# A change to a kernel

A Trainium2 kernel in raw Bass. Each change is traced through the code before it is run; then its result is given, and at the end why.

## The inputs

From the reference program:

~~~python
D_MODEL = 1024
BATCH = 1
SEQ = 512
DEPTH = 2
DEC_BATCH = 1
DEC_SEQ = 64
PAST_LEN = 512
CHUNK = 64
Q_BLOCK = 128
EPS = 1e-6
F32 = jnp.float32
RW_HEADS = 8
RW_HEAD_DIM = 64
RW_WIDTH = RW_HEADS * RW_HEAD_DIM
RW_DECAY_LORA = 64
RW_ICLR_LORA = 64
RW_GATE_LORA = 128
RW_SPLITS = (RW_WIDTH, RW_WIDTH, RW_WIDTH, RW_DECAY_LORA, RW_ICLR_LORA, RW_GATE_LORA)
RW_COLS = sum(RW_SPLITS)
RW_GN_EPS = 64e-5
SA_HEADS = 8
SA_KV_HEADS = 2
SA_HEAD_DIM = 64
SA_WIDTH = SA_HEADS * SA_HEAD_DIM
IDX_HEADS = 4
IDX_DIM = 64
TOPK_MAX = 256
ROPE_THETA = 500000.0
ROPE_DIM = SA_HEAD_DIM // 4
INDEX_SCALE = (IDX_DIM ** -0.5) * (IDX_HEADS ** -0.5)
SA_SPLITS = (SA_WIDTH, SA_KV_HEADS * SA_HEAD_DIM, SA_KV_HEADS * SA_HEAD_DIM, IDX_HEADS * IDX_DIM, IDX_DIM, IDX_HEADS)
SA_COLS = sum(SA_SPLITS)
RET_HEADS = 4
RET_HEAD_DIM = 128
RET_WIDTH = RET_HEADS * RET_HEAD_DIM
RET_ROPE_BASE = 10000.0
RET_COLS = 4 * RET_WIDTH
N_BRANCH = 3
GATE_COLS = N_BRANCH * D_MODEL
def setup_inputs(seed: int = 0) -> dict:
    key = jax.random.key(seed)
    ks = iter(jax.random.split(key, 32))
    nrm = lambda shape, scale: jax.random.normal(next(ks), shape, F32) * scale
    D = D_MODEL
    return {
        'x_prompt': nrm((BATCH, SEQ, D), 1.0),
        'x_sample': nrm((DEC_BATCH, DEC_SEQ, D), 1.0),
        'cache_dsa_k': nrm((DEPTH, DEC_BATCH, PAST_LEN, SA_KV_HEADS, SA_HEAD_DIM), 1.0),
        'cache_dsa_v': nrm((DEPTH, DEC_BATCH, PAST_LEN, SA_KV_HEADS, SA_HEAD_DIM), 1.0),
        'cache_dsa_ik': nrm((DEPTH, DEC_BATCH, PAST_LEN, IDX_DIM), 1.0),
        'state_rwkv': nrm((DEPTH, DEC_BATCH, RW_HEADS, RW_HEAD_DIM, RW_HEAD_DIM), 1.0),
        'state_rwkv_shift': nrm((DEPTH, DEC_BATCH, RW_COLS), 1.0),
        'state_ret': nrm((DEPTH, DEC_BATCH, RET_HEADS, RET_HEAD_DIM, RET_HEAD_DIM), 1.0),
        'norm1_g': 1.0 + nrm((DEPTH, D), 0.05),
        'w_in': nrm((DEPTH, D, IN_COLS), D ** -0.5),
        'rwkv_mu': jax.random.uniform(next(ks), (DEPTH, RW_COLS), F32),
        'rwkv_w0': nrm((DEPTH, RW_WIDTH), 0.5),
        'rwkv_w2': nrm((DEPTH, RW_DECAY_LORA, RW_WIDTH), 0.5 * RW_DECAY_LORA ** -0.5),
        'rwkv_a0': nrm((DEPTH, RW_WIDTH), 0.1),
        'rwkv_a2': nrm((DEPTH, RW_ICLR_LORA, RW_WIDTH), 0.5 * RW_ICLR_LORA ** -0.5),
        'rwkv_g2': nrm((DEPTH, RW_GATE_LORA, RW_WIDTH), RW_GATE_LORA ** -0.5),
        'rwkv_k_k': 0.85 + nrm((DEPTH, RW_WIDTH), 0.1),
        'rwkv_k_a': 1.0 + nrm((DEPTH, RW_WIDTH), 0.1),
        'rwkv_r_k': nrm((DEPTH, RW_HEADS, RW_HEAD_DIM), 0.1),
        'rwkv_lnx_g': 1.0 + nrm((DEPTH, RW_WIDTH), 0.05),
        'w_br_rwkv': nrm((DEPTH, RW_WIDTH, D), RW_WIDTH ** -0.5),
        'w_br_dsa': nrm((DEPTH, SA_WIDTH, D), SA_WIDTH ** -0.5),
        'w_br_ret': nrm((DEPTH, RET_WIDTH, D), RET_WIDTH ** -0.5),
        'w_o': nrm((DEPTH, D, D), D ** -0.5),
        'norm2_g': 1.0 + nrm((DEPTH, D), 0.05),
        'w_up': nrm((DEPTH, D, D_FF), D ** -0.5),
        'w_down': nrm((DEPTH, D_FF, D), D_FF ** -0.5),
        'final_norm_g': 1.0 + nrm((D,), 0.05),
    }
def setup_inputs(seed=0):
    import zlib
    import numpy as np
    out = dict(_drawn_inputs(seed))
    spreads = {}
    factors = {'rwkv_lnx_g': 2.915}
    for name, (base, spread) in spreads.items():
        noise = np.random.default_rng([zlib.crc32(name.encode()), seed]).standard_normal(out[name].shape)
        drawn = base * np.exp(spread * noise) if base else spread * noise
        out[name] = __import__('jax').numpy.asarray(drawn.astype(out[name].dtype))
    for name, factor in factors.items():
        out[name] = (out[name] * factor).astype(out[name].dtype)
    return out
~~~

## The kernel

This version passes the check below. Parts that the changes do not touch are left out, as marked.

~~~python
from contextlib import ExitStack
import numpy as np
import concourse.bass as bass
from concourse import mybir
F32 = mybir.dt.float32
F32R = mybir.dt.float32r
ALU = mybir.AluOpType
ACT = mybir.ActivationFunctionType
EXP_LN = "natural_log_exp_and_others"
P = 128
DEPTH = 2
D = 1024
KT = D // P
TP, TS = 512, 64
T = TP + TS
# ... lines 16 to 30 left out
FF = 4
N_RET, N_SA, N_RW, N_GATE = 16, 9, 14, 24
T_RET = 0
# ... lines 34 to 38 left out
T_WO = T_BR + 12
T_MLP = T_WO + KT
NT = T_MLP + FF * 2 * KT
RAW, SPLIT = 4, 2
assert NT % RAW == 0 and NT % SPLIT == 0
U_BR = T_BR
U_WO = U_BR + 24
U_MLP = U_WO + KT
NU = U_MLP + FF * 2 * KT
# ... lines 48 to 53 left out
FILL_STEP = ((3, 2), (3, 3), (3, 2), (2, 2), (0, 0))
# ... lines 55 to 69 left out
def fill_range(b, h, part):
    first = 8 * sum(map(sum, FILL_STEP[:b])) + h * sum(FILL_STEP[b]) + (FILL_STEP[b][0] if part else 0)
    return first, first + FILL_STEP[b][part]
# ... lines 73 to 76 left out
def done(first, end):
    return range(first // KT, end // KT)
def done_halves(first, end):
    return range(first // (KT // 2), end // (KT // 2))
PARAMS = {}
for _name, _n in (("g1", 8), ("g2", 8), ("mu", 14), ("w0", 4), ("a0", 4), ("k_k", 4), ("k_a", 4),
# ... lines 83 to 96 left out
def free_before(u, layer, back=0):
    same = [w for w in range(NU) if w != T_SPARE and buffer_of(w) == buffer_of(u)]
    return layer * len(same) + (sum(1 for w in same if w < u) + START + back)
def used_after(t, layer, half=0):
    return layer * (2 * NT) + (2 * t + (1 if half == 1 else 2))
def layer_of(t, l):
    return t[bass.ds(l, 1), :, :].rearrange("a p n -> p (a n)")
def build(nc, dr, outs):
    with ExitStack() as ctx:
        def sb(name, shape, dt=F32):
            return ctx.enter_context(nc.sbuf_tensor(name, shape, dt))
        def sem(name):
            return ctx.enter_context(nc.semaphore(name))
        x = sb("x", [P, KT, T])
        act_hi = sb("act_hi", [P, KT, T], F32R)
        act_lo = sb("act_lo", [P, KT, T], F32R)
        w_raw = sb("w_raw", [P, RAW, 1024])
        w_hi = sb("w_hi", [P, SPLIT, 1024], F32R)
        w_lo = sb("w_lo", [P, SPLIT, 1024], F32R)
        y_mix = sb("y_mix", [P, 8, T])
        ysa = y_mix[:, 0:4, :]
        yret = y_mix[:, 4:8, :]
        cst = sb("cst", [P, 5 * P])
        ident, ones, blk, rot_sa, rot_ret = (cst[:, P * i:P * i + P] for i in range(5))
        masks = sb("masks", [P, NMASK, C])
        small = sb("small", [P, 16])
        par = sb("par", [P, 80])
        mu_own = sb("mu_own", [P, 16])
        region_a = sb("region_a", [P, 4 * TX + 12])
        n_root = sb("n_root", [P, T])
# ... lines 127 to 134 stand in the diff
                self.at = 0
            def __call__(self, *shape):
                n = int(np.prod(shape))
                assert self.at + n <= WORDS_B, (self.at, n)
                v = region_b[:, self.at:self.at + n]
                self.at += n
# ... lines 141 to 145 left out
        n_sq = ra[:, 0:2 * T].rearrange("p (a b) -> p a b", b=T)
        n_sum = ra[:, 2 * T:3 * T]
        n_rs = n_root[:, :]
# ... lines 149 to 210 left out
                for t in (y_mix[:, :, :], x[:, :, :])]
        cp = Carve()
        cp.at = w_at
        p_sq, p_rs, p_rk, p_bv, p_y = (cp(2, TX) for _ in range(5))
        gate_in = ysa[:, 0:3, :]
        merged = yret[:, 0:2, :]
# ... lines 217 to 224 stand in the diff
        turned = [bank[1], bank[3]]
        gate_dram = nc.dram_tensor("gate_scratch", (N_GATE, P, T), F32, kind="Internal").ap()
        x_dram = nc.dram_tensor("x_scratch", (P, KT, T), F32, kind="Internal").ap()
        y_dram = nc.dram_tensor("y_scratch", (P, KT, T), F32, kind="Internal").ap()
        R5, C9 = 5, NC
# ... lines 230 to 239 left out
        w_high, w_split, w_used = sem("w_high"), sem("w_split"), sem("w_used")
        dense_free = [sem("dense_free0"), sem("dense_free1")]
        sq_ready, sq_summed, ssq_ready, rs_ready = sem("sq_ready"), sem("sq_summed"), sem("ssq_ready"), sem("rs_ready")
# ... lines 243 to 273 left out
        both = lambda *names: [name + str(p) for name in names for p in (0, 1)]
# ... lines 275 to 279 left out
        mlp_relu, mlp_sq, mlp_act, mlp_split, fin = (
            sem("mlp_relu"), sem("mlp_sq"), sem("mlp_act"), sem("mlp_split"), sem("fin"))
        waited_pe, waited_dve, waited_pool = sem("waited_pe"), sem("waited_dve"), sem("waited_pool")
        block = ctx.enter_context(nc.Block())
# ... lines 284 to 287 left out
        def out_of(ps):
            return ps.rearrange("p (a b) -> p a b", b=512)[:, :, 0:HALF]
        def halves(t):
            return t.rearrange("p (a b) -> p a b", b=HALF)
# ... lines 292 to 295 left out
        root_twice = n_rs.unsqueeze(1).broadcast_to([P, 2, T])
# ... lines 297 to 301 left out
        def _(sp):
# ... lines 303 to 316 left out
            with sp.Fori(1, DEPTH * NT // RAW) as g:
                for s in range(RAW):
                    sp.wait_ge(w_split, (g - 1) * RAW + s + 1)
# ... lines 320 to 327 left out
        def _(pool):
            def split(g, s, used):
                v = s % SPLIT
                pool.wait_ge(w_loaded[s], g * 16 + 16)
                if used is not None:
                    pool.wait_ge(w_used, used)
                if used is not None:
                    pool.sem_inc(waited_pool, 1)
                nc.gpsimd.tensor_scalar(w_hi[:, v, :], w_raw[:, s, :], 1.0, 1.0, ALU.mult,
                                        ALU.mult).then_inc(w_high, 1)
                pool.wait_ge(w_high, g * RAW + s + 1)
                nc.gpsimd.tensor_tensor(w_lo[:, v, :], w_raw[:, s, :], w_hi[:, v, :].bitcast(F32),
                                        ALU.subtract).then_inc(w_split, 1)
            for s in range(RAW):
                split(0, s, 2 * (s - SPLIT + 1) if s >= SPLIT else None)
            with pool.Fori(1, DEPTH * NT // RAW) as g:
                for s in range(RAW):
                    split(g, s, g * (2 * RAW) + 2 * (s - SPLIT + 1))
        @block.tensor
        def _(pe):
            def acc(out, lhsT, rhs, start, stop):
                return nc.tensor.matmul(out, lhsT, rhs, start=start, stop=stop, skip_group_check=True)
            def wide(out, lhsT, rhs, width, start=True, stop=True):
                acc(out[:, 0:512], lhsT, rhs[:, 0:512], start, stop)
                return acc(out[:, 512:width], lhsT, rhs[:, 512:width], start, stop)
            def dense_slice(buf, slot, hi, lo, w_k, x_k, first, stop):
                wh, wl = (w[:, slot, w_k * P:w_k * P + P] for w in (w_hi, w_lo))
                parts = [(slice(512 * i, 512 * i + HALF), slice(HALF * i, HALF * i + HALF)) for i in range(2)]
                for out, tok in parts:
                    acc(buf[:, out], wh, hi[:, x_k, tok], first, False)
                    acc(buf[:, out], wh, lo[:, x_k, tok], False, False)
                for out, tok in parts:
                    mm = acc(buf[:, out], wl, hi[:, x_k, tok], False, stop)
                return mm
            def dense_tile(slot, buffer, split_count, free_count, hi, lo, k0=0, ks=KT, half=0, fresh=None, used=2):
                buf = dense[buffer]
                pe.wait_ge(w_split, split_count)
                pe.wait_ge(dense_free[buffer], free_count)
                for k in range(ks):
                    if fresh:
# ... lines 368 to 373 stand in the diff
            def fill(l, t0, slices):
                for s in range(*slices):
                    t, k = t0 + s // KT, s % KT
                    buffer = buffer_of(t)
                    if k == 0:
                        pe.wait_ge(w_split, l * NT + (t + 1))
                        pe.wait_ge(dense_free[buffer], free_before(t, l))
                    mm = dense_slice(dense[buffer], t % SPLIT, act_hi, act_lo, k, k, k == 0, k == KT - 1)
                    if k == KT - 1:
                        mm.then_inc(w_used, 4 if t == T_SPARE - 1 else 2)
            def fill_halves(l, slices):
                for s in range(*slices):
                    t, at = T_GATE_RW + s // KT, s % KT
                    half, k0 = at // (KT // 2), 2 * (at % (KT // 2))
                    if at == 0:
                        pe.wait_ge(w_split, l * NT + (t + 1))
                        if t == T_GATE_RW:
                            pe.wait_ge(dense_free[0], free_before(t, l))
                        else:
                            pe.wait_ge(gate_first, l * (N_GATE - GATES_DSA) + (t - T_GATE_RW))
                    if at == KT // 2:
                        pe.wait_ge(dense_free[0], free_before(t, l))
                    out, tok = dense[0][:, 512 * half:512 * half + HALF], slice(HALF * half, HALF * half + HALF)
                    for k in (k0, k0 + 1):
                        wh, wl = (w[:, t % SPLIT, k * P:k * P + P] for w in (w_hi, w_lo))
                        acc(out, wh, act_hi[:, k, tok], k == 0, False)
                        acc(out, wh, act_lo[:, k, tok], False, False)
# ... lines 401 to 411 stand in the diff
                    pe.wait_ge(rope_done, l * 16 + n)
                elif n >= 2:
                    pe.wait_ge(rope_done, l * 16 + (n - 1))
                wide(mix[n % 2 if n < 8 else 0], mat, src[:, n % 2, :], T).then_inc(rope_rot, 1)
            def retention_step(l, i, n, s_in, s_mid):
                ch = l * C9 + 2 * i
                chunks = n // C
                first = 4 * i
                def early(n):
                    nonlocal first
                    if i < 4:
                        fill(l, T_SA, (first, first + n))
                        first += n
# ... lines 425 to 431 left out
                for h in range(4):
                    mm = acc(bank[2][0:n, h * P:h * P + n], k_st[:, h, 0:n], q_st[:, h, 0:n], True, True)
# ... lines 434 to 438 left out
                for q in range(chunks):
                    for h in range(4):
                        mm = acc(bank[q][:, h * P:(h + 1) * P], k_tm[q * C:(q + 1) * C, h, :],
# ... lines 442 to 446 left out
                for h in range(4):
                    acc(bank[3][:, h * P:h * P + n], v_tm[0:n, h, :], sc_sb[0:n, h, 0:n], h == 0, False)
                for h in range(4):
                    mm = acc(bank[3][:, h * P:h * P + C], s_in[:, h, :], q_dec[:, h, 0:C], False, chunks == 1)
                mm.then_inc(ret_cross, 1)
                if chunks == 2:
# ... lines 453 to 455 left out
                    for h in range(4):
                        mm = acc(bank[3][:, h * P + C:h * P + 2 * C], s_mid[:, h, :], q_dec[:, h, C:2 * C], False, True)
                    mm.then_inc(ret_cross, 1)
            def rwkv_body(l, body, f, s):
                rows2 = [slice(0, C), slice(C, P)]
                def per_block(out, lhsT, rhs, blocks=None, at=0):
                    blocks = blocks or range(4 * STEP_CHUNKS[f])
                    for n, g in enumerate(blocks):
                        for rows in rows2:
                            b = slice(g * C, g * C + C)
                            mm = acc(out[rows, at + n * C:at + n * C + C], lhsT[rows, b], rhs[rows, b], True, True)
                    return mm
                if f is not None:
# ... lines 469 to 478 left out
                    def turn():
# ... lines 480 to 482 left out
                        for src, dst in ((TkT, bank[1]), (ka, bank[2]), (be, bank[3])):
                            for g in range(4 * STEP_CHUNKS[f]):
                                for rows in rows2:
                                    b = slice(g * C, g * C + C)
                                    acc(dst[rows, b], src[rows, b], masks[rows, M_EYE, :], True, True)
# ... lines 488 to 507 left out
                if s is not None:
# ... lines 509 to 517 left out
                    def chunk_r(q):
# ... lines 519 to 522 left out
                        for rows, g, o in blocks(q):
                            acc(r_ps[rows, o], al_[rows, g], Z[rows, o], True, False)
                            mm = acc(r_ps[rows, o], LkT_[rows, g], Vt_[rows, g], False, True)
                        mm.then_inc(ch_pe.sem, 1)
                    def chunk_u(q):
                        pe.wait_ge(ch_act.sem, ch_act.at("r", l, 2 * s + q))
                        passed()
                        for rows, g, o in blocks(q):
                            mm = acc(u_ps[rows, o], XT_[rows, g], R_sb[rows, o], True, True)
                        mm.then_inc(ch_pe.sem, 1)
                    def chunk_yz(q):
                        pe.wait_ge(ch_act.sem, ch_act.at("u", l, 2 * s + q))
                        passed()
                        for rows, g, o in blocks(q):
                            acc(z_ps[rows, o], kat_[rows, g], Vt_[rows, g], True, False)
                            mm = acc(z_ps[rows, o], bet_[rows, g], U_sb[rows, o], False, True)
                        mm.then_inc(ch_pe.sem, 1)
                        for rows, g, o in blocks(q):
                            acc(y_ps[rows, o], Z[rows, o], rh_[rows, g], True, False)
                            acc(y_ps[rows, o], U_sb[rows, o], TbT_[rows, g], False, False)
                            mm = acc(y_ps[rows, o], Vt_[rows, g], TkT_[rows, g], False, True)
# ... lines 544 to 546 left out
                if s is None:
# ... lines 548 to 556 left out
                elif f is None:
# ... lines 558 to 596 left out
                        beside(9 + 2 * n)
            def passed():
                pe.sem_inc(waited_pe, 1)
            with pe.Fori(0, DEPTH) as l:
                for t in range(N_RET):
                    fresh = (lambda k: pe.wait_ge(act_ready, l * (2 * KT) + (k + 1))) if t == 0 else None
# ... lines 603 to 609 stand in the diff
                    retention_step(l, i, P, st0, st1)
                retention_step(l, 4, C, st_s, None)
                pe.wait_ge(ret_state, l * C9 + C9)
                for h in range(4):
                    pe.wait_ge(post_act.sem, post_act.at(f"sq{h}", l))
                    wide(mix[h % 2], ones, t_raw[:, h % 2, :], T).then_inc(post_pe, 1)
                piece = 0
                for t in range(N_SA):
                    if t >= 2:
                        tile(l, T_SA + t, T_SA + t, act_hi, act_lo)
                    if t == 0:
                        pe.wait_ge(post_dve, l * 4 + 4)
                    if t == 3:
                        pe.wait_ge(sa_wraw, l + 1)
                        passed()
                        for b in range(5):
                            n = P if b < 4 else C
                            mm = acc(bank[3][0:n, 4 * b:4 * b + 4], s_tcos[C:P, 0, b * P:b * P + n],
# ... lines 628 to 639 left out
                    if t >= 5:
# ... lines 641 to 647 left out
                        for i in range(4):
                            rows = slice((i % 2) * C, (i % 2) * C + C)
                            for lo, hi in IX_PIECES[b]:
# ... lines 651 to 655 left out
                                if b < 4:
                                    mm = acc(out, lhsT, ki[rows, lo:hi], True, True)
                                elif lo == 0:
                                    mm = acc(out, lhsT, ki[rows, T:T + hi], True, True)
                                else:
                                    acc(out[:, 0:TP - lo], lhsT, ki[rows, T + lo:T + TP], True, True)
                                    mm = acc(out[:, TP - lo:hi - lo], lhsT, ki[rows, TP:T], True, True)
# ... lines 663 to 665 left out
                def scores(b, h):
# ... lines 667 to 673 left out
                    if b < 4:
                        mm = acc(mix[half][0:n, 0:(b + 1) * P], lhsT, keys_t[:, 0:(b + 1) * P], True, True)
                    else:
                        acc(dense[half][0:n, 0:512], lhsT, keys_t[:, T:T + TP], True, True)
                        mm = acc(dense[half][0:n, 512:T], lhsT, keys_t[:, TP:T], True, True)
# ... lines 679 to 686 left out
                for b in range(5):
                    n, keys = (P, (b + 1) * P) if b < 4 else (C, T)
                    nb = (keys + P - 1) // P
                    for h in range(8):
# ... lines 691 to 705 left out
                        for kb in range(nb):
                            w = min(P, keys - kb * P)
                            vv = v_new[:, kb, :] if b < 4 else v_old[:, kb, :] if kb < 4 else v_new[:, 4, :]
                            mm = acc(turned[half][half * C:half * C + C, 0:n],
# ... lines 710 to 713 left out
                        if run == 31:
                            pe.wait_ge(dense_free[0], free_before(T_GATE_RW, l))
                            pe.wait_ge(dense_free[1], free_before(U_BR + 1, l))
# ... lines 717 to 719 left out
                for j in range(4):
# ... lines 721 to 723 left out
                    wide(dense[j % 2], blk, sq_t[:, j % 2, :], TX).then_inc(lora_pe.sem, 1)
                pe.wait_ge(in_rw, l * 48 + 48)
                for j in range(4):
                    w_ps, a_ps = (mix, dense)[j % 2]
# ... lines 728 to 732 left out
                    wide(w_ps, lora_wa[0:C, j * P:(j + 1) * P], xwa[0:C, :], TX)
                    wide(a_ps, lora_wa[C:P, j * P:(j + 1) * P], xwa[C:P, :], TX).then_inc(lora_pe.sem, 1)
# ... lines 735 to 739 left out
                pe.wait_ge(dense_free[0], free_before(U_BR, l))
                for g in range(2):
                    sums = [(p, 2 * g + p, (mix, dense)[p]) for p in (0, 1)]
                    for p, j, ps in sums:
                        if g:
                            pe.wait_ge(gn_dve.sem, gn_dve.at(f"out{p}", l, g - 1))
                        wide(ps[0], blk, a_kk[:, j, :], TX).then_inc(gn_pe.sem, 1)
                    for p, j, ps in sums:
                        pe.wait_ge(gn_act.sem, gn_act.at(f"sq{p}", l, g))
                        wide(ps[1], blk, p_sq[:, p, :], TX).then_inc(gn_pe.sem, 1)
                    for p, j, ps in sums:
                        pe.wait_ge(gn_dve.sem, gn_dve.at(f"rk{p}", l, g))
                        wide(ps[0], blk, p_rk[:, p, :], TX).then_inc(gn_pe.sem, 1)
                    for p, j, ps in sums:
                        pe.wait_ge(gn_act.sem, gn_act.at(f"rs{p}", l, g))
                        wide(ps[1], lora_g[:, j * P:(j + 1) * P], xg, TX).then_inc(gn_pe.sem, 1)
                pe.wait_ge(gn_dve.sem, gn_dve.at("out1", l, 1))
                for mp in range(4):
                    for b in range(3):
                        for mi in range(2):
                            n = (mp * 3 + b) * 2 + mi
                            fresh = (lambda k, b=b: pe.wait_ge(br_split, l * 12 + b * 4 + k + 1)) \
                                if mp == 0 and mi == 0 else None
                            tile(l, T_BR + mp * 3 + b, U_BR + n, in_hi, in_lo, k0=b * 4, ks=4, half=mi, fresh=fresh)
                for m in range(KT):
                    fresh = (lambda k: pe.wait_ge(br_gated, l * KT + k + 1)) if m == 0 else None
                    tile(l, T_WO + m, U_WO + m, act_hi, act_lo, fresh=fresh)
                def mlp_chunk(c, first=False):
                    for m in range(2 * KT):
                        up = m < KT
                        fresh = None
                        if first and m == 0:
# ... lines 772 to 785 stand in the diff
                return nc.scalar.activation(out, in_, func, **kw)
            def taken(l, u, t, half=0):
                act.wait_ge(w_used, used_after(t, l, half))
                return out_of(dense[buffer_of(u)])
            def squares(n, waits, high, gain, gains=None):
                nc.scalar.preload_act_table_set(EXP_LN)
                for k in range(KT):
                    waits(k)
                    if k >= 2:
                        act.wait_ge(sq_summed, n * (KT - 2) + max(1, k - 2))
                    op(n_sq[:, k % 2, :], x[:, k, :], ACT.Square).then_inc(sq_ready, 1)
                    if k == 0 and gains is not None:
                        act.wait_ge(in_par, gains)
                    op(high[:, k, :], x[:, k, :], ACT.Copy, scale=pr(gain, k)).then_inc(high_ready, 1)
            def root(out, ps, width, scale, eps_col):
# ... lines 801 to 809 stand in the diff
                ch = l * C9 + 2 * i
                act.wait_ge(ret_pe.sem, ret_pe.at("turned", l, i))
                op(v_tm[0:n], bank[1][0:n, :].rearrange("p (h e) -> p h e", e=P), ACT.Copy).then_inc(ret_act.sem, 1)
                act.wait_ge(ret_cross, START + ch + n // C)
                op(yret[:, :, bass.ds(i * P, n)], bank[3][:, :].rearrange("p (h t) -> p h t", t=P)[:, :, 0:n],
                   ACT.Copy).then_inc(ret_act.sem, 1)
            def gate_away(l, t, gate_out):
                u = T_GATE + t
                act.wait_ge(dense_free[buffer_of(u)], free_before(u, l, 1))
# ... lines 819 to 832 left out
            def rwkv_body(l, body, f, s, ended):
                if f is not None:
# ... lines 835 to 851 left out
                if s is not None:
# ... lines 853 to 867 left out
                if s is None:
# ... lines 869 to 876 left out
                elif f is None:
# ... lines 878 to 912 left out
                        beside(9 + 2 * n)
            for s in (*dense_free, ret_cross, ch_z, mlp_split):
                act.sem_inc(s, START)
            act.dma_start(par[:, 0:NPAR], dr["par"][0]).then_inc(in_par, 16)
            act.wait_ge(in_par, 16)
            squares(0, lambda k: act.wait_ge(in_x[k], 16), act_hi, "g1")
# ... lines 919 to 925 stand in the diff
                for t in range(N_RET):
                    if t < 8 and t >= 2:
                        act.wait_ge(rope_done, l * 16 + (t - 1))
                    if t < 8:
                        buf = taken(l, T_RET + t, T_RET + t)
                        op(halves(t_raw[:, t % 2, :]), buf, ACT.Copy, scale=1.0 if t < 4 else RET_SCALE).then_inc(rope_raw, 1)
                        act.wait_ge(rope_raw, l * 16 + (t + 1))
                        act.sem_inc(dense_free[t % 2], 1)
# ... lines 934 to 952 left out
                def post_rs(h):
# ... lines 954 to 956 left out
                    root(t_cos[:, h % 2, :], mix[h % 2], T, 1.0 / P, 0).then_inc(post_act.sem, 1)
# ... lines 958 to 969 left out
                for t in range(N_SA):
# ... lines 971 to 976 left out
                    if n is not None:
                        act.wait_ge(rope_done, l * 16 + (n - 1))
                    if n is not None:
                        buf = taken(l, u, u)
                        op(halves(s_raw[:, n % 2, :]), buf, ACT.Copy).then_inc(rope_raw, 1)
                        act.wait_ge(rope_raw, l * 16 + (n + 1))
                        act.sem_inc(dense_free[u % 2], 1)
# ... lines 984 to 1064 left out
                for j in range(4):
                    w_ps, a_ps = (mix, dense)[j % 2]
# ... lines 1067 to 1097 left out
                for g in range(2):
# ... lines 1099 to 1101 left out
                    for p in (0, 1):
                        act.wait_ge(gn_pe.sem, gn_pe.at(f"var{p}", l, g))
                        root(p_rs[:, p, :], (mix, dense)[p][1], TX, 1.0 / C, 1).then_inc(gn_act.sem, 1)
                for b in range(3):
# ... lines 1106 to 1109 left out
                    for k in range(4):
                        if b == 0:
                            op(in_hi[:, k, 0:TP], a_kk[:, k, 0:TP], ACT.Copy)
                            op(in_hi[:, k, TP:T], a_kk[:, k, SX:TX], ACT.Copy).then_inc(br_high, 1)
                        else:
                            op(in_hi[:, b * 4 + k, :], (ysa, yret)[b - 1][:, k, :], ACT.Copy).then_inc(br_high, 1)
                act.wait_ge(br_split, l * 12 + 8)
                def load_gate(n):
                    mp, b, mi = n // 6, n // 2 % 3, n % 2
                    if n >= 3:
                        u = U_BR + n - 3
                        act.wait_ge(dense_free[u % 2], free_before(u, l, 1))
                    act.dma_start(gate_in[:, n % 3, :], gate_dram[b * KT + mp * 2 + mi]).then_inc(in_gate[n % 3], 16)
                def merged_high(mp):
                    for mi in range(2):
                        act.wait_ge(br_merged, l * KT + (2 * mp + mi + 1))
                        op(act_hi[:, 2 * mp + mi, :], merged[:, mi, :], ACT.Copy).then_inc(br_mhigh, 1)
                for n in range(2):
                    load_gate(n)
                for n in range(24):
                    if n + 2 < 24:
                        load_gate(n + 2)
                    act.wait_ge(in_gate[n % 3], l * 128 + (16 * (n // 3) + 16))
                    op(gate_in[:, n % 3, :], gate_in[:, n % 3, :], ACT.Sigmoid).then_inc(gate_ready, 1)
                    if n % 6 == 0 and n:
# ... lines 1135 to 1141 stand in the diff
                    for m in range(KT):
                        act.wait_ge(mlp_relu, l * (FF * KT) + c * KT + (m + 1))
                        if m >= 2:
                            act.wait_ge(mlp_split, START + l * (FF * KT) + c * KT + m - 1)
                        else:
                            act.wait_ge(mlp_split, START + l * (FF * KT) + c * KT)
                        op(sq_m[:, m % 2, :], relu_m[:, m % 2, :], ACT.Square).then_inc(mlp_sq, 1)
# ... lines 1149 to 1155 stand in the diff
            v = nc.vector
            def settle():
                v.drain()
            def passed():
                dve.sem_inc(waited_dve, 1)
            def sum_square(n, k):
                if not 1 <= k <= KT - 2:
                    return
                dve.wait_ge(sq_ready, n * KT + (k + 1))
                v.tensor_tensor(n_sum, n_sq[:, 0, :] if k == 1 else n_sum, n_sq[:, k % 2, :],
                                ALU.add).then_inc(sq_summed, 1)
                settle()
            def low_part(n, k, hi, lo, gain):
# ... lines 1169 to 1181 stand in the diff
            def rope(l, n, raw, tc, tr, cos, sin, dst, rows=P):
                s = slice(0, rows)
                dve.wait_ge(rope_raw, l * 16 + (n + 1))
                v.tensor_tensor(tc[s, n % 2, :], raw[s, n % 2, :], cos[s], ALU.mult)
                dve.wait_ge(rope_rot, l * 16 + (n + 1))
                v.tensor_tensor(tr[s, n % 2, :], mix[n % 2 if n < 8 else 0][s, 0:T], sin[s], ALU.mult)
                settle()
                v.tensor_tensor(dst, tc[s, n % 2, :], tr[s, n % 2, :], ALU.add).then_inc(rope_done, 1)
            def retention_step(l, i, n, s_in, s_mid, s_out):
# ... lines 1191 to 1203 left out
                for q, (a, z) in enumerate([(s_in, s_mid), (s_mid, s_out)][0:n // C]):
# ... lines 1205 to 1210 left out
                    v.tensor_tensor(z[:, :, :], st_t[:, :, :], bank[q].rearrange("p (h e) -> p h e", e=P),
                                    ALU.add).then_inc(ret_state, 1)
# ... lines 1213 to 1226 left out
            def gate_half(l, i):
                u, half = T_GATE_RW + i // 2, i % 2
                t = u - T_GATE
                dve.wait_ge(w_used, used_after(u, l, half + 1))
# ... lines 1231 to 1234 left out
                v.tensor_tensor(gate_out[:, t % 2, tok], dense[0][:, 512 * half:512 * half + HALF], n_rs[:, tok],
                                ALU.mult).then_inc(dense_free[0] if half else gate_first, 1)
            def rwkv_body(l, body, f, s, ended):
                if f is not None:
# ... lines 1239 to 1267 left out
                if s is not None:
# ... lines 1269 to 1324 left out
            with dve.Fori(0, DEPTH) as l:
                dve.wait_ge(in_ret, l * 16 + 16)
                dve.wait_ge(rs_ready, l * 2 + 1)
# ... lines 1328 to 1336 left out
                for t in range(8, N_RET):
# ... lines 1338 to 1340 left out
                    dve.wait_ge(w_used, used_after(T_RET + t, l))
                    dst = rv[:, t - 8, :] if t < 12 else rg[:, t - 12, :]
                    mm = v.tensor_tensor(halves(dst), out_of(dense[t % 2]), halves(n_rs), ALU.mult)
                    mm.then_inc(dense_free[t % 2], 1)
                    if t >= 12:
                        dve.wait_ge(dense_free[t % 2], free_before(T_RET + t, l, 1))
                        dve.sem_inc(ret_gate, 1)
# ... lines 1348 to 1376 left out
                for n in range(8, 16):
                    rows = C if n == 10 else P
                    dst = qi[:, n - 8, :] if n < 10 else ki[0:C, 0:T] if n == 10 else k_rope if n == 11 else ysa[:, n - 12, :]
                    if n == 10:
                        dve.wait_ge(rope_raw, l * 16 + 11)
                        v.tensor_tensor(s_tcos[C:P, 0, :], s_raw[C:P, 0, :], n_rs[C:P], ALU.mult).then_inc(sa_wraw, 1)
                    if n == 11:
                        dve.wait_ge(w_used, used_after(T_SA + 3, l))
                        v.tensor_tensor(halves(v_ch), out_of(dense[(T_SA + 3) % 2]), halves(n_rs), ALU.mult).then_inc(sa_v, 1)
                        dve.wait_ge(sa_v, l + 1)
                        dve.sem_inc(dense_free[(T_SA + 3) % 2], 1)
# ... lines 1388 to 1400 left out
                    if 11 <= n <= 14:
                        b = n - 10
                        nq, keys = (P if b < 4 else C), IX_KEYS[b]
                        for i in range(4):
# ... lines 1405 to 1409 left out
                            else:
                                v.scalar_tensor_tensor(sc, rel, hw, sc, ALU.mult, ALU.add).then_inc(ix_dve, 1)
# ... lines 1412 to 1420 left out
                def gate_scaled(t):
                    u = T_GATE + t
                    dve.wait_ge(w_used, used_after(u, l))
# ... lines 1424 to 1426 left out
                    v.tensor_tensor(halves(gate_dsa[:, t % 2, :]), out_of(dense[u % 2]), halves(n_rs),
                                    ALU.mult).then_inc(dense_free[u % 2], 1)
                def shift_raws(tiles):
                    for t in tiles:
# ... lines 1431 to 1434 left out
                        dve.wait_ge(w_used, used_after(u, l))
                        if t >= 2:
                            dve.wait_ge(shift_mu, l * N_RW + (t - 1))
                        buf = out_of(dense[u % 2])
# ... lines 1439 to 1444 left out
                        dve.sem_inc(dense_free[u % 2], 1)
                        v.tensor_copy(shift_out[:, t:t + 15:14], cur[:, TP:TX + 1:TX - TP])
                def token_shift(tiles):
                    for t in tiles:
# ... lines 1449 to 1451 left out
                        v.scalar_tensor_tensor(shifted[t], pt[:, t % 2, 1:TX + 1], mu_own[:, t:t + 1], d_t, ALU.mult,
                                               ALU.add).then_inc(shift_dve, 1)
# ... lines 1454 to 1499 left out
                for j in range(4):
                    dve.wait_ge(lora_pe.sem, lora_pe.at(f"ssq{j}", l))
                    v.tensor_scalar(clamped[:, j, :], dense[j % 2][:, 0:TX], 1e-24, None, ALU.max).then_inc(lora_dve.sem, 1)
                dve.wait_ge(in_rw, l * 48 + 48)
                for j in range(4):
                    dve.wait_ge(lora_act.sem, lora_act.at(f"sig{j}", l))
                    v.tensor_tensor_scan(cum[:, j, :], cmask, lw[:, j % 2, :], 0.0, ALU.mult, ALU.add).then_inc(lora_dve.sem, 1)
                    v.tensor_scalar(d_t, a_b[:, j, :], -1.0, pr("k_a", j), ALU.add, ALU.mult)
                    settle()
                    v.scalar_tensor_tensor(a_k[:, j, :], d_t, 1.0, a_k[:, j, :], ALU.add, ALU.mult)
# ... lines 1510 to 1527 left out
                for g in range(2):
                    tiles = [(p, 2 * g + p, (mix, dense)[p]) for p in (0, 1)]
                    for p, j, ps in tiles:
                        dve.wait_ge(gn_pe.sem, gn_pe.at(f"mean{p}", l, g))
                        v.scalar_tensor_tensor(p_y[:, p, :], ps[0][:, 0:TX], -1.0 / C, a_kk[:, j, :], ALU.mult,
                                               ALU.add).then_inc(gn_dve.sem, 1)
# ... lines 1534 to 1542 left out
                    v.tensor_tensor(p_y[:, :, :], p_y[:, :, :], p_bv[:, :, :], ALU.add)
# ... lines 1544 to 1548 left out
                for b in range(3):
                    if b:
                        dve.wait_ge(y_back, l * 16 + 16)
                    for k in range(4):
                        dve.wait_ge(br_high, l * 12 + (b * 4 + k + 1))
                        hi = in_hi[:, b * 4 + k, :].bitcast(F32)
                        lo = in_lo[:, b * 4 + k, :]
# ... lines 1556 to 1561 left out
                def merged_low(mp):
                    for mi in range(2):
                        m = mp * 2 + mi
                        dve.wait_ge(br_mhigh, l * KT + (m + 1))
                        v.tensor_tensor(act_lo[:, m, :], merged[:, mi, :], act_hi[:, m, :].bitcast(F32),
                                        ALU.subtract).then_inc(br_gated, 1)
                    settle()
                for n in range(24):
# ... lines 1570 to 1573 left out
                    dve.wait_ge(w_used, used_after(T_BR + n // 2, l, 0 if mi else 1))
                    dve.wait_ge(gate_ready, l * 24 + (n + 1))
                    ps, gate = out_of(dense[u % 2]), halves(gate_in[:, n % 3, :])
                    if b == 0:
                        v.tensor_tensor(halves(merged[:, mi, :]), ps, gate, ALU.mult).then_inc(dense_free[u % 2], 1)
                        continue
                    v.tensor_tensor(halves(gated[:, mi, :]), ps, gate, ALU.mult).then_inc(dense_free[u % 2], 1)
                    settle()
                    mm = v.tensor_tensor(merged[:, mi, :], merged[:, mi, :], gated[:, mi, :], ALU.add)
# ... lines 1583 to 1587 left out
                for m in range(KT):
                    residual(l, l * 2 + 1, m, T_WO + m, (U_WO + m) % 2, in_hi, in_lo, "g2")
                settle()
                dve.wait_ge(rs_ready, l * 2 + 2)
                passed()
                def mlp_chunk(c, end=False):
                    def low(m):
                        dve.wait_ge(mlp_act, l * (FF * KT) + c * KT + (m + 1))
                        v.tensor_tensor(in_lo[:, KT + m, :], sq_m[:, m % 2, :], in_hi[:, KT + m, :].bitcast(F32),
                                        ALU.subtract).then_inc(mlp_split, 1)
                    for m in range(KT):
# ... lines 1599 to 1608 stand in the diff
                    if end:
                        dve.wait_ge(in_par, l * 16 + 32)
# ... lines 1611 to 1620 stand in the diff
                mlp_chunk(FF - 1, end=True)
            dve.wait_ge(rs_ready, 2 * DEPTH + 1)
            for k in range(KT):
                v.scalar_tensor_tensor(x[:, k, :], x[:, k, :], pr("g1", k), n_rs, ALU.mult, ALU.mult).then_inc(fin, 1)
def channel_tiles(a):
    return np.moveaxis(a.reshape(a.shape[:-1] + (-1, P)), -1, -2)
def rope_tables(width, freqs, rows):
# ... lines 1628 to 1630 left out
    cos, sin = np.ones((rows, T), np.float32), np.zeros((rows, T), np.float32)
# ... lines 1632 to 1643 left out
def constants():
    f32 = np.float32
    eye = np.eye(P, dtype=f32)
    blk = np.kron(np.eye(2, dtype=f32), np.ones((C, C), f32))
    cst = np.concatenate([eye, np.ones((P, P), f32), blk, rotation(64, 8), rotation(128, 64)], 1)
# ... lines 1649 to 1664 left out
    cmask = np.ones((P, NC, 65), f32)
# ... lines 1666 to 1671 left out
def kernel(**inputs):
# ... lines 1673 to 1679 left out
    for l in range(DEPTH):
# ... lines 1681 to 1687 left out
        for c in range(FF):
            stream.append(weight_tiles(a["w_up"][l][:, c * D:(c + 1) * D]))
            stream.append(weight_tiles(a["w_down"][l][c * D:(c + 1) * D, :]))
    arrays["stream"] = np.ascontiguousarray(np.concatenate(stream, 0))
    cols = {"g1": a["norm1_g"], "g2": a["norm2_g"], "mu": a["rwkv_mu"], "w0": a["rwkv_w0"], "a0": a["rwkv_a0"],
            "k_k": a["rwkv_k_k"], "k_a": a["rwkv_k_a"], "r_k": a["rwkv_r_k"].reshape(DEPTH, -1),
            "lnx": a["rwkv_lnx_g"], "shift": a["state_rwkv_shift"][:, 0]}
    arrays["par"] = np.zeros((DEPTH + 1, P, NPAR), np.float32)
    arrays["par"][:DEPTH] = np.concatenate([channel_tiles(cols[n]) for n in PARAMS], 2)
    arrays["par"][DEPTH, :, 0:KT] = channel_tiles(a["final_norm_g"])
    arrays["lora_wa"] = np.concatenate([a["rwkv_w2"], a["rwkv_a2"]], 1)
    arrays["lora_g"] = a["rwkv_g2"]
    arrays["st_ret"] = a["state_ret"][:, 0].transpose(0, 2, 1, 3).reshape(DEPTH, P, 512)
    arrays["st_rw"] = a["state_rwkv"][:, 0].reshape(DEPTH, 4, 2, C, C).transpose(0, 2, 4, 1, 3).reshape(DEPTH, P, 256)
    arrays["k_old"] = a["cache_dsa_k"][:, 0].reshape(DEPTH, TP, P).transpose(0, 2, 1)
    arrays["ik_old"] = a["cache_dsa_ik"][:, 0].transpose(0, 2, 1)
    arrays["v_old"] = a["cache_dsa_v"][:, 0].reshape(DEPTH, 4, P, P).transpose(0, 2, 1, 3).reshape(DEPTH, P, 512)
# ... lines 1705 to 1708 left out
    shapes = {"y": (P, KT, T), "k_new": (DEPTH, P, T), "v_new": (DEPTH, P, T), "ik_new": (DEPTH, C, T),
              "shift": (DEPTH, P, 28), "st_rw_p": (DEPTH, P, 256), "st_rw_s": (DEPTH, P, 256),
# ... lines 1711 to 1725 left out
~~~

## The check

Each version is built for the chip and then run in the instruction-level simulator with its race detector on. The run must end, and the outputs must be finite and agree with the reference within bounds. A version can fail by a data race, a semaphore race, a deadlock, NaN or inf, wrong values, a read of memory that it has not written, or a refusal by the build. The simulator fills memory that was never written with NaN and refuses most reads of bytes that still belong to an earlier tile.

## Change 1, to the kernel above

~~~diff
--- before.py
+++ after.py
@@ -127,8 +127,8 @@
         WORDS_B = 21184
         with nc.sbuf_tensor("region_b", [P, WORDS_B], F32) as region_b:
             pass
-        in_hi = sb("in_hi", [P, 16, T], F32R)
-        in_lo = sb("in_lo", [P, 16, T], F32R)
+        in_hl = sb("in_hl", [P, 16, 2 * T], F32R)
+        in_hi, in_lo = in_hl[:, :, 0:T], in_hl[:, :, T:2 * T]
         ra = region_a
         class Carve:
             def __init__(self):
@@ -217,8 +217,12 @@
         gated = yret[:, 2:4, :]
         relu_m = yret[:, 0:2, :]
         sq_m = yret[:, 2:4, :]
-        dense = [ctx.enter_context(nc.psum_tensor(f"dense{i}", [P, 1024], F32)) for i in range(2)]
-        mix = [ctx.enter_context(nc.psum_tensor(f"mix{i}", [P, 1024], F32)) for i in range(2)]
+        banks = ctx.enter_context(nc.psum_tensor("banks", [P, 4096], F32))
+        dense = [banks[:, 1024 * i:1024 * i + 1024] for i in range(2)]
+        mix = [banks[:, 2048 + 1024 * i:3072 + 1024 * i] for i in range(2)]
+        third = 2 * T // 3
+        mlp_banks = [banks[:, 0:1536], banks[:, 2560:4096]]
+        mlp_sums = banks[:, 1536:2560]
         r_ps, y_ps, z_ps = (dense[1][:, 256 * i:256 * i + 256] for i in range(3))
         u_ps = r_ps
         bank = [mix[0][:, 0:512], mix[0][:, 512:1024], mix[1][:, 0:512], mix[1][:, 512:1024]]
@@ -368,6 +372,20 @@
                         fresh(k)
                     mm = dense_slice(buf, slot, hi, lo, half * ks + k, k0 + k, k == 0, k == ks - 1)
                 mm.then_inc(w_used, used)
+            def mlp_tile(m, split_count, free_count, k0, fresh):
+                buf = mlp_banks[m % 2]
+                pe.wait_ge(w_split, split_count)
+                pe.wait_ge(dense_free[m % 2], free_count)
+                for k in range(KT):
+                    if fresh:
+                        fresh(k)
+                    wh, wl = (w[:, m % SPLIT, k * P:k * P + P] for w in (w_hi, w_lo))
+                    for i in range(3):
+                        acc(buf[:, 512 * i:512 * i + third], wh, in_hl[:, k0 + k, third * i:third * i + third],
+                            k == 0, i == 2 and k == KT - 1)
+                    acc(buf[:, 0:third], wl, in_hl[:, k0 + k, 0:third], False, k == KT - 1)
+                    mm = acc(buf[:, 512:512 + T - third], wl, in_hl[:, k0 + k, third:T], False, k == KT - 1)
+                mm.then_inc(w_used, 2)
             def tile(l, t, u, hi, lo, **kw):
                 dense_tile(t % SPLIT, u % 2, l * NT + t + 1, free_before(u, l), hi, lo,
                            used=1 if kw.get("ks") == 4 else 2, **kw)
@@ -401,11 +419,11 @@
                         mm = acc(out, wl, act_hi[:, k, tok], False, k == KT - 1)
                     if k == KT - 1:
                         mm.then_inc(w_used, 3 if half and t == T_SPARE - 1 else 1)
-            def sum_squares(n):
+            def sum_squares(n, sums):
                 pe.wait_ge(sq_summed, n * (KT - 2) + KT - 2)
-                wide(mix[0], ones, n_sum, T, True, False)
                 pe.wait_ge(sq_ready, n * KT + KT)
-                wide(mix[0], ones, n_sq[:, 1, :], T, False, True).then_inc(ssq_ready, 1)
+                wide(sums, ones, n_sum, T, True, False)
+                wide(sums, ones, n_sq[:, 1, :], T, False, True).then_inc(ssq_ready, 1)
             def rotate(l, n, mat, src):
                 pe.wait_ge(rope_raw, l * 16 + (n + 1))
                 if n >= 8:
@@ -603,7 +621,7 @@
                     tile(l, T_RET + t, T_RET + t, act_hi, act_lo, fresh=fresh)
                     if t == 0:
                         pe.wait_ge(in_const, 32)
-                        sum_squares(l * 2)
+                        sum_squares(l * 2, mix[0])
                     if 1 <= t <= 8:
                         rotate(l, t - 1, rot_ret, t_raw)
                 for i in range(4):
@@ -772,14 +790,16 @@
                             fresh = lambda k: pe.wait_ge(act_ready, l * (2 * KT) + (KT + k + 1))
                         if m == KT:
                             fresh = lambda k: pe.wait_ge(mlp_split, START + l * (FF * KT) + c * KT + k + 1)
-                        dense_tile(m % SPLIT, m % 2, l * NT + T_MLP + c * (2 * KT) + m + 1,
-                                   free_before(U_MLP + m, l) + c * KT, in_hi, in_lo, k0=0 if up else KT, fresh=fresh)
                         if first and m == 0:
-                            sum_squares(l * 2 + 1)
+                            pe.wait_ge(dense_free[1], free_before(U_MLP + 1, l))
+                        mlp_tile(m, l * NT + T_MLP + c * (2 * KT) + m + 1, free_before(U_MLP + m, l) + c * KT,
+                                 0 if up else KT, fresh)
+                        if first and m == 0:
+                            sum_squares(l * 2 + 1, mlp_sums)
                 mlp_chunk(0, True)
                 with pe.Fori(1, FF) as c:
                     mlp_chunk(c)
-            sum_squares(2 * DEPTH)
+            sum_squares(2 * DEPTH, mix[0])
         @block.scalar
         def _(act):
             def op(out, in_, func, **kw):
@@ -801,9 +821,9 @@
                 op(out, ps[:, 0:width], ACT.Ln, scale=scale, bias=small[:, eps_col:eps_col + 1])
                 nc.scalar.drain()
                 return op(out, out, ACT.Exp, scale=-0.5)
-            def norm_root(n):
+            def norm_root(n, sums):
                 act.wait_ge(ssq_ready, n + 1)
-                root(n_rs, mix[0], T, 1.0 / D, 0).then_inc(rs_ready, 1)
+                root(n_rs, sums, T, 1.0 / D, 0).then_inc(rs_ready, 1)
             def after_dve(l, u0):
                 return lambda k: act.wait_ge(dense_free[(u0 + k) % 2], free_before(u0 + k, l, 1))
             def retention_step(l, i, n):
@@ -919,7 +939,7 @@
             act.wait_ge(in_const, 32)
             with act.Fori(0, DEPTH) as l:
                 act.dma_start(r_tab, dr["r_tab"]).then_inc(in_ret, 16)
-                norm_root(l * 2)
+                norm_root(l * 2, mix[0])
                 act.dma_start(r_con, dr["r_con"]).then_inc(in_con, 16)
                 act.dma_start(st_s[:, :, :], layer_of(dr["st_ret"], l).rearrange("p (h e) -> p h e", e=P)).then_inc(in_con, 16)
                 act.dma_start(x_dram, x[:, :, :]).then_inc(x_away, 16)
@@ -1135,7 +1155,7 @@
                         merged_high(n // 6 - 1)
                 merged_high(3)
                 squares(l * 2 + 1, after_dve(l, U_WO), in_hi, "g2")
-                norm_root(l * 2 + 1)
+                norm_root(l * 2 + 1, mlp_sums)
                 act.wait_ge(act_ready, l * (2 * KT) + 2 * KT)
                 act.dma_start(par[:, 0:NPAR], dr["par"][bass.ds(l + 1, 1), :, :].rearrange("a p n -> p (a n)")).then_inc(in_par, 16)
                 with act.Fori(0, FF) as c:
@@ -1149,7 +1169,7 @@
                         nc.scalar.drain()
                         op(in_hi[:, KT + m, :], sq_m[:, m % 2, :], ACT.Copy).then_inc(mlp_act, 1)
                 squares(l * 2 + 2, after_dve(l, U_MLP + (FF - 1) * 2 * KT + KT), act_hi, "g1", l * 16 + 32)
-            norm_root(2 * DEPTH)
+            norm_root(2 * DEPTH, mix[0])
             act.wait_ge(out_stored, DEPTH * OUTS)
         @block.vector
         def _(dve):
@@ -1169,13 +1189,29 @@
                 dve.wait_ge(high_ready, n * KT + (k + 1))
                 v.scalar_tensor_tensor(lo[:, k, :], x[:, k, :], pr(gain, k), hi[:, k, :].bitcast(F32), ALU.mult,
                                        ALU.subtract).then_inc(act_ready, 1)
+            def low_thirds(m):
+                edge = 512 + T - third
+                return (mlp_banks[m % 2][:, edge:edge + 640].rearrange("p (a b) -> p a b", b=320)[:, :, 0:third // 2],
+                        mlp_banks[m % 2][:, 1024 + third // 2:1024 + third])
+            def mlp_add(m):
+                buf, (rest, rest_end) = mlp_banks[m % 2], low_thirds(m)
+                first, end = x[:, m, 0:third], x[:, m, third:T]
+                in_two = first.rearrange("p (a b) -> p a b", b=third // 2)
+                v.tensor_tensor(first, first, buf[:, 0:third], ALU.add)
+                v.tensor_tensor(end, end, buf[:, 512:512 + T - third], ALU.add)
+                settle()
+                v.tensor_tensor(in_two, in_two, rest, ALU.add)
+                v.tensor_tensor(end, end, rest_end, ALU.add).then_inc(dense_free[m % 2], 1)
             def residual(l, n, m, t, buffer, hi, lo, gain):
                 if m:
                     sum_square(n, m - 1)
                     low_part(n, m - 1, hi, lo, gain)
                 dve.wait_ge(w_used, used_after(t, l))
-                v.tensor_tensor(halves(x[:, m, :]), halves(x[:, m, :]), out_of(dense[buffer]),
-                                ALU.add).then_inc(dense_free[buffer], 1)
+                if buffer is None:
+                    mlp_add(m)
+                else:
+                    v.tensor_tensor(halves(x[:, m, :]), halves(x[:, m, :]), out_of(dense[buffer]),
+                                    ALU.add).then_inc(dense_free[buffer], 1)
                 if m == KT - 1:
                     settle()
                     low_part(n, m, hi, lo, gain)
@@ -1599,10 +1635,15 @@
                         dve.wait_ge(w_used, used_after(T_MLP + m, l) + c * (4 * KT))
                         if m >= 2:
                             dve.wait_ge(mlp_sq, l * (FF * KT) + c * KT + (m - 1))
-                        v.scalar_tensor_tensor(halves(relu_m[:, m % 2, :]), out_of(dense[m % 2]), 0.0, halves(n_rs), ALU.max,
-                                               ALU.mult).then_inc(dense_free[m % 2], 1)
-                        dve.wait_ge(dense_free[m % 2], free_before(U_MLP + m, l, 1) + c * KT)
-                        dve.sem_inc(mlp_relu, 1)
+                        buf, (rest, rest_end), up = mlp_banks[m % 2], low_thirds(m), relu_m[:, m % 2, :]
+                        v.tensor_copy(up[:, 0:third], buf[:, 0:third])
+                        v.tensor_copy(up[:, third:T], buf[:, 512:512 + T - third])
+                        settle()
+                        in_two = up[:, 0:third].rearrange("p (a b) -> p a b", b=third // 2)
+                        v.tensor_tensor(in_two, in_two, rest, ALU.add)
+                        v.tensor_tensor(up[:, third:T], up[:, third:T], rest_end, ALU.add).then_inc(dense_free[m % 2], 1)
+                        settle()
+                        v.scalar_tensor_tensor(up, up, 0.0, n_rs, ALU.max, ALU.mult).then_inc(mlp_relu, 1)
                         if m:
                             low(m - 1)
                     low(KT - 1)
@@ -1611,10 +1652,10 @@
                         passed()
                     for m in range(KT):
                         if end:
-                            residual(l, l * 2 + 2, m, T_MLP + (FF - 1) * 2 * KT + KT + m, m % 2, act_hi, act_lo, "g1")
+                            residual(l, l * 2 + 2, m, T_MLP + (FF - 1) * 2 * KT + KT + m, None, act_hi, act_lo, "g1")
                             continue
                         dve.wait_ge(w_used, used_after(T_MLP + KT + m, l) + c * (4 * KT))
-                        v.tensor_tensor(halves(x[:, m, :]), halves(x[:, m, :]), out_of(dense[m % 2]), ALU.add).then_inc(dense_free[m % 2], 1)
+                        mlp_add(m)
                     settle()
                 with dve.Fori(0, FF - 1) as c:
                     mlp_chunk(c)
~~~

### Trace

1. Hunks in order.
- SBUF: `in_hi` and `in_lo` become the column halves of one `in_hl` [P,16,1152].
- PSUM: one `banks` [P,4096]. dense[0] is banks 0-1, dense[1] 2-3, mix[0] 4-5, mix[1] 6-7. `mlp_banks` are banks 0-2 and 5-7, `mlp_sums` is 3-4, and `third` = 384.
- PE: new `mlp_tile` (w_split, dense_free, w_used +2).
- `sum_squares` takes a target, and both its waits now come first.
- The retention call passes mix[0]. The MLP call adds a dense_free[1] wait and targets mlp_sums. The final call uses mix[0].
- ACT: `norm_root` takes the matching target at three calls.
- DVE: `low_thirds` and `mlp_add` are new, and `residual` branches on `buffer is None`.
- DVE up path: copy, add, scale, with mlp_relu on the last instruction. The self-wait on dense_free is gone.
- DVE down path: `mlp_add`.

2. Do the matmul columns match what DVE collects? The row `in_hl[:, k]` is hi tokens 0..575, then lo tokens 0..575. Third 0 (0:384) is hi 0..383 to buf 0:384. Third 1 (384:768) is hi 384..575 to buf 512:704, then lo 0..191 to 704:896. Third 2 (768:1152) is lo 192..575 to 1024:1408. `wl` adds hi 0:384 to buf 0:384, and hi 384:576 to 512:704, since T-third = 192. So wh·hi, wh·lo and wl·hi are all formed, as in `dense_slice`.

3. `low_thirds`: edge = 704. The slice 704:1344 is 640 wide, viewed as 2 x 320 and cut to 192. Row 0 is 704:896 (lo 0..191) and row 1 is 1024:1216 (lo 192..383). The second piece, 1216:1408, is lo 384..575. `in_two` splits 0:384 into 2 x 192, so the shapes agree and every token gets its own low part. The values are right.

4. Accumulation flags: at k=0 each third starts with `start` true in its own 2 KiB bank (0, 512 and 1024 are bank edges, also from base 2560 = 5·512). The trailing `wl` matmuls use False in banks whose columns are already set. The Trainium skill's PSUM page says `first_mm` clears a whole bank's bits. Each bank gets one such matmul per tile and no second group, so nothing is lost. Each output is 384 or 192 wide, inside one bank.

5. First MLP tile, banks 0-2: bank 2 belongs to dense[1], whose last user is U_WO+7. NT%4==0 with T_MLP = T_BR+20 and NT = T_BR+84 makes T_BR a multiple of 4. So U_WO and U_MLP are even and U_WO+7 is on buffer 1. Can PE overwrite bank 2 while DVE reads it? The added `pe.wait_ge(dense_free[1], free_before(U_MLP + 1, l))` includes the release of U_WO+7. That also frees bank 3 for `mlp_sums`.

6. Tile m=1, banks 5-7: the last mix users are the group-norm matmuls and their readers. PE passed `gn_dve.at("out1", l, 1)` before the branch tiles, and branch and W_O tiles use only dense. ACT's `root` of the var sums was awaited through `gn_act "rs"`. These banks are idle.

7. ACT reads banks 3-4 in `norm_root(l*2+1, mlp_sums)` while PE may write tile 1 in 5-7: no common bank. `sum_squares` writes 3-4 while DVE may take tile 0 from 0-2, also disjoint. DVE in fact waits for rs_ready first. The next write to bank 3 or 4 is in the following layer or the final sum, behind DVE work that followed rs_ready.

8. Middle trips: tile m waits for `free_before(U_MLP + m, l) + c * KT`. Sixteen tiles a chunk give 8 releases per buffer, which is KT. Both DVE paths increment dense_free[m%2] once per tile. w_used rises by 2 per tile, matching `used_after` and `c * (4 * KT)`. Counts hold at c=0 and at c=3.

9. Leaving the MLP: down tile 7 sits in banks 5-7, and the next `sum_squares(..., mix[0])` writes banks 4-5. With only the sq_summed wait (squares through k=6), its first matmul could meet DVE's read of tile 7. The moved `pe.wait_ge(sq_ready, n * KT + KT)` needs Square k=7, which ACT issues after `after_dve` sees tile 7 released. So bank 5 is free. Does this move create a cycle? Square 7 waits for sq_summed at n*6+5, and nothing in it waits for PE; no cycle. The next layer's tile 0 (banks 0-1) waits for tile 6's release. Tile 1 (banks 2-3) waits for tile 7's, and tile 6 was read earlier on DVE.

10. DVE order within `mlp_add`: two adds, `settle()`, then adds onto the same halves, so read-after-write is drained. The last add alone carries the increment, and the preceding `in_two` add has none. The skill calls this queue strict FIFO and says the next operation starts when the pipe is empty, but warns that this is no visibility fence for a dependent read. The two adds touch separate bytes, so neither reads the other. The consumer waits on the completion of the later one, so the earlier has ended. The ACT pair `in_hi[:, k, 0:TP]`, `in_hi[:, k, TP:T]` has the same form on another engine, which alone proves nothing for DVE. A slight risk stays.

11. Up path: copies, settle, adds, settle, then `scalar_tensor_tensor(up, up, 0.0, n_rs, ALU.max, ALU.mult)` = max(v,0)·rs, the old formula. The removed self-wait protected `sem_inc(mlp_relu)`; now mlp_relu comes from the writing instruction itself. The reuse of `relu_m` is held by `mlp_sq ... (m - 1)`, which still precedes the first copy. For m<2 of a later chunk, `low(KT-1)` has waited for ACT's copies. Each DVE instruction has at most one PSUM input, and the SBUF inputs start at partition 0.

12. Operand readiness: the second wh matmul now reads hi and lo together. `fresh` waits for act_ready KT+k+1 (low_part follows high_ready) and, at m==KT, for mlp_split. Both halves are written by then. Rewriting `in_hi[:, KT+m]` in the next chunk follows mlp_relu of a later up tile, behind the older down matmuls on PE.

13. The overlay: in_hl reuses region_b's space, 16·1152 = 18432 words, the same total as before and below 21184. Rows 0:12 now cover words 0..13823 instead of 0..6911 and 9216..16127. Could the copy of `a_kk` into `in_hi[:, 0:4]` overwrite `a_kk`? Its carve is left out. Words 2304..4607 are newly touched during b=0. region_a has 4·TX+12 words, room for a [4,TX] tensor, but the placement is not shown. This remains open and supports no failure. From the MLP on, all rows were occupied before as well.

14. Build: PSUM totals 4096 fp32, the same full 16 KiB. SBUF is unchanged. Slices of `banks` replace tensors that were only sliced or rearranged in the printed lines.

15. Weighing: no printed line yields a fault. The riskiest new access is the write of mix[0]'s bank 5 right after tile 7, closed by the moved sq_ready wait; next is bank 2 at the first MLP tile, closed by the added dense_free[1] wait. The hidden overlay is the residual doubt. The forecast is that the version passes.

Verdict before the run: it passes the check (chance of passing: 83 in 100).

### Result

The version passed the check. It also gave the right result on a Trainium2 chip.

## Why change 1 passed

A near version failed with a data race:

~~~text
PsumBankConflict: PSUM bank conflict (core 0): DVE READ(banks) and the earlier PE WRITE(banks) both use PSUM bank 5, partitions 0-31, and nothing orders them: the earlier instruction is PE instruction #18566 and engine DVE is only synchronized with PE instructions through #18564.
Prior Instruction I-10596 :  PE Matmult out=[dt.float32@banks_set+2560:[[4096, 128], [1, 64]]] in=[dt.float32@region_a_set+1664:[[2320, 128], [1, 64]], dt.float32@cst_set+128:[[640, 128], [1, 128]]] start_tensor_calc=True stop_tensor_calc=False tile_size=(128, 128) tile_position=(0, 0) 
[cut]
~~~

From that version to this one:

~~~diff
--- before.py
+++ after.py
@@ -422,6 +422,6 @@
             def sum_squares(n, sums):
                 pe.wait_ge(sq_summed, n * (KT - 2) + KT - 2)
+                pe.wait_ge(sq_ready, n * KT + KT)
                 wide(sums, ones, n_sum, T, True, False)
-                pe.wait_ge(sq_ready, n * KT + KT)
                 wide(sums, ones, n_sq[:, 1, :], T, False, True).then_inc(ssq_ready, 1)
             def rotate(l, n, mat, src):
~~~

The place where this could most easily break is bank 5. `mlp_banks[1]` is `banks[:, 2560:4096]`, and the second half of `mix[0]` also starts at 2560. The last down tile (m = 7) sits there while the final `sum_squares(2 * DEPTH, mix[0])` is next on PE.

The `sq_summed` wait needs only `sum_square` for k = 6. DVE runs that at the head of `residual` for m = 7, before `mlp_add(7)` reads the bank. In this version `pe.wait_ge(sq_ready, n * KT + KT)` comes before both `wide` calls. The eighth Square is issued only after `after_dve` sees the `dense_free[1]` increment on the last add of `mlp_add(7)`, so the reads are finished.

In the near version that wait stood between the two calls. Its message names a PE write at `banks_set+2560`, 64 columns, from `region_a_set+1664`. That is `n_sum` at column 512 (1152 + 512), the second piece of the first `wide`. DVE was synchronized only through #18564, two instructions before #18566. The DVE read is likely `mlp_add(7)`, and the call is likely the final sum, because in the next layer a whole tile comes in between, and its `fresh` waits on `act_ready` reach the `low_part` that DVE runs after `mlp_add(7)` and `settle()`.

The deciding rule is in the message and on the PSUM page: two engines on one bank and quadrant must be ordered.

The trace in hindsight. The forecast was right. Step 9 decided it: it named bank 5, down tile 7, the too-weak `sq_summed` wait and the moved `sq_ready` wait.

One phrase in step 9 is false: "nothing in it waits for PE". Square 7 waits for `dense_free` and `sq_summed`, and DVE raises both behind `w_used` waits that PE satisfies. There is still no cycle, because those PE tiles precede the sum. Step 9 is also loose in "its first matmul could meet DVE's read of tile 7": the first matmul of the sum writes only bank 4, and it is the second piece of the first `wide` that writes bank 5, as the message shows.

Step 13 rested on the left-out placement of `a_kk`. The simulator and chip results settle that doubt for the values, and the doubt in step 10 about the single increment on the last add.

To carry over. When PSUM tiles are re-cut so that an accumulator shares a bank with another buffer, check that the wait before the first write into the shared bank covers the last read of its old contents, not just the arrival of the new operand.
